# A change to a kernel

A Trainium2 kernel in raw Bass. Each change is traced through the code before it is run; then its result is given, and at the end why.

## The inputs

From the reference program:

~~~python
D_MODEL = 1024
BATCH = 1
SEQ = 256
DEPTH = 1
DEC_BATCH = 1
DEC_SEQ = 1024
PAST_LEN = 256
GRID_W = 64
EPS = 1e-6
D_HY = 512
HY_SHORT = 3
N_BANDS = 8
FILT_EMB = 1 + 2 * N_BANDS
FILT_HID = 64
DECAY_SLOW = -math.log(1e-2) / 1.5
DECAY_FAST = -math.log(1e-2) / 0.3
D_FN = 512
N_FN_GROUPS = 4
FN_GROUP = D_FN // N_FN_GROUPS
D_RG = 1024
N_RG_BLOCKS = 8
RG_BLOCK = D_RG // N_RG_BLOCKS
RG_CONV = 4
RG_C = 8.0
D_FF = -(-8 * D_MODEL // (3 * 256)) * 256
D_IN = 3 * D_HY + D_FN + 2 * D_RG + 3 * D_MODEL
SPLITS = (3 * D_HY, 3 * D_HY + D_FN, 3 * D_HY + D_FN + D_RG, 3 * D_HY + D_FN + 2 * D_RG)
kernel_name = 'hybrid_hyena_fnet_rglru_prefix_step'
_drawn_inputs = setup_inputs
def setup_inputs(seed: int = 0) -> dict:
    key = jax.random.key(seed)
    ks = iter(jax.random.split(key, 48))
    def nrm(shape, scale):
        return jax.random.normal(next(ks), shape, jnp.float32) * scale
    D = D_MODEL
    lam_u = jax.random.uniform(next(ks), (DEPTH, 2, D_RG), jnp.float32, 0.9, 0.999)
    return {
        'x_prompt': nrm((BATCH, SEQ, D), 1.0),
        'x_sample': nrm((DEC_BATCH, DEC_SEQ, D), 1.0),
        'c': nrm((DEC_BATCH, D), 1.0),
        'state_rglru': nrm((DEC_BATCH, DEPTH, 2, D_RG), 0.5),
        'c_ctx': nrm((D,), 1.0),
        'norm1_g': 1.0 + nrm((DEPTH, D), 0.02),
        'norm2_g': 1.0 + nrm((DEPTH, D), 0.02),
        'w_ada': nrm((DEPTH, D, 6 * D), 0.5 * D ** -0.5),
        'b_ada': nrm((DEPTH, 6 * D), 0.01),
        'w_in': nrm((DEPTH, D, D_IN), D ** -0.5),
        'hy_conv_w': nrm((DEPTH, HY_SHORT, 3 * D_HY), HY_SHORT ** -0.5),
        'hy_conv_b': nrm((DEPTH, 3 * D_HY), 0.01),
        'hy_f_w1': nrm((DEPTH, FILT_EMB, FILT_HID), FILT_EMB ** -0.5),
        'hy_f_b1': nrm((DEPTH, FILT_HID), 0.1),
        'hy_f_w2': nrm((DEPTH, FILT_HID, FILT_HID), FILT_HID ** -0.5),
        'hy_f_b2': nrm((DEPTH, FILT_HID), 0.1),
        'hy_f_w3': nrm((DEPTH, FILT_HID, 4 * D_HY), FILT_HID ** -0.5),
        'hy_f_freq': 1.0 + nrm((DEPTH, FILT_HID), 0.1),
        'hy_bias': nrm((DEPTH, 2, D_HY), 0.1),
        'w_a': nrm((DEPTH, D_HY, D), D_HY ** -0.5),
        'w_b': nrm((DEPTH, D_FN, D), D_FN ** -0.5),
        'rg_conv_w': nrm((DEPTH, RG_CONV, D_RG), RG_CONV ** -0.5),
        'rg_conv_b': nrm((DEPTH, D_RG), 0.01),
        'rg_wr': nrm((DEPTH, 2, N_RG_BLOCKS, RG_BLOCK, RG_BLOCK), RG_BLOCK ** -0.5),
        'rg_br': nrm((DEPTH, 2, D_RG), 0.01),
        'rg_wi': nrm((DEPTH, 2, N_RG_BLOCKS, RG_BLOCK, RG_BLOCK), RG_BLOCK ** -0.5),
        'rg_bi': nrm((DEPTH, 2, D_RG), 0.01),
        'rg_lam': jnp.log(lam_u) - jnp.log1p(-lam_u),
        'w_c': nrm((DEPTH, D_RG, D), D_RG ** -0.5),
        'w_o': nrm((DEPTH, D, D), D ** -0.5),
        'w_gu': nrm((DEPTH, D, 2 * D_FF), D ** -0.5),
        'w_down': nrm((DEPTH, D_FF, D), D_FF ** -0.5),
        'final_g': 1.0 + nrm((D,), 0.02),
    }
def setup_inputs(seed=0):
    import zlib
    import numpy as np
    out = dict(_drawn_inputs(seed))
    spreads = {}
    factors = {'state_rglru': 8.0,
     'norm1_g': 3.687,
     'norm2_g': 8.0,
     'rg_br': 29.325,
     'rg_bi': 26.166,
     'final_g': 7.554,
     'rg_conv_b': 6.258}
    for name, (base, spread) in spreads.items():
        noise = np.random.default_rng([zlib.crc32(name.encode()), seed]).standard_normal(out[name].shape)
        drawn = base * np.exp(spread * noise) if base else spread * noise
        out[name] = __import__('jax').numpy.asarray(drawn.astype(out[name].dtype))
    for name, factor in factors.items():
        out[name] = (out[name] * factor).astype(out[name].dtype)
    return out
~~~

## The kernel

This version passes the check below. Parts that the changes do not touch are left out, as marked.

~~~python
import math
from contextlib import ExitStack
import numpy as np
import concourse.bass as bass
from concourse import mybir
F32 = mybir.dt.float32
F32R = mybir.dt.float32r
ALU = mybir.AluOpType
ACT = mybir.ActivationFunctionType
AX_X = mybir.AxisListType.X
P = 128
D = 1024
KD = D // P
LAT, CTX = 1024, 256
T = LAT + CTX
NL, NC = LAT // P, CTX // P
NT = NL + NC
PIECES = [(0, 512, 0), (512, 1024, 0), (1024, 1280, 1)]
SEQS = [(0, LAT, 0), (LAT, T, 1)]
D_HY = 512
CH = D_HY // P
# ... lines 22 to 36 left out
MIX_BANKS = 5
# ... lines 38 to 43 left out
R_CONV, R_CONVB, R_BR, R_BI, R_ST = 512, 516, 517, 519, 521
# ... lines 45 to 47 left out
L2_TILE0 = TILES_L1
# ... lines 49 to 139 left out
        for out, terms, first in ((w[i], terms_w, None), (x[i], terms_x, temp(12 + s))):
            sums.append((out, [(a, c) for a, c in terms if abs(c) > 1e-9], first))
    for k in range(4):
        for out, terms, first in sums:
# ... lines 144 to 155 left out
class Chain:
    def __init__(self, eng, sem):
        self.eng, self.sem, self.n = eng, sem, 0
# ... lines 159 to 167 left out
    def add(self, ins):
        ins.then_inc(self.sem, 1)
        self.n += 1
    def settle(self):
        if self.n:
            self.eng.wait_ge(self.sem, self.n)
    def restart(self):
        self.settle()
        if self.n:
            self.eng.sem_clear(self.sem)
        self.n = 0
# ... lines 179 to 181 left out
    def add(self, out, a, b):
        self.chain.loose(self.dve.tensor_tensor(out, a, b, ALU.add))
# ... lines 184 to 191 left out
class MixUnits:
# ... lines 193 to 196 left out
    def bank(self, j):
        return j % MIX_BANKS
    def nth(self, it, j):
        b = j % MIX_BANKS
        return it * self.uses(b) + (self.base[b] + j // MIX_BANKS)
    def after(self, passes):
        return [self.base[b] + passes * self.uses(b) for b in range(MIX_BANKS)]
def places(buf, width, first=0):
# ... lines 205 to 234 left out
def build_program(nc, dr):
    ctx = ExitStack()
    with ctx:
        def sem(name):
            return ctx.enter_context(nc.semaphore(name))
        def sb(stack, name, shape, dt=F32):
            return stack.enter_context(nc.sbuf_tensor(name, shape, dt))
# ... lines 242 to 244 left out
        st = ExitStack()
# ... lines 246 to 262 left out
        sp_w = sb(ctx, "sp_w", [P, 6, 2 * KD])
# ... lines 264 to 277 left out
        st = ExitStack()
# ... lines 279 to 281 left out
        rstd_ctx = x_sq[1][:, LAT:T]
# ... lines 283 to 290 left out
        st = ExitStack()
# ... lines 292 to 299 left out
        ss_k = sb(st, "ss_k", [P, 2, P])
        taps_sq_b = kstage[:, 0:2 * NT, :]
        st.close()
# ... lines 303 to 314 stand in the diff
        fn_ch = sb(st, "fn_ch", [P, 4, P])
        fn_t = sb(st, "fn_t", [P, NT, 2, P])
        fn_u = sb(st, "fn_u", [P, NT, P])
# ... lines 318 to 320 left out
        fn_y = fn_u[:, :, :].rearrange("p n c -> p (n c)")
        fn_tmp = fn_c[:, :, :, :].rearrange("p n d c -> p (n d) c")
        st = ExitStack()
# ... lines 324 to 341 left out
        st = ExitStack()
# ... lines 343 to 352 left out
        wo_first.append(sb(early, "wo_first1", [P, D], F32R))
# ... lines 354 to 362 left out
        st = ExitStack()
# ... lines 364 to 367 left out
        st = ExitStack()
        wf_hi = list(w_hi) + [sb(st, f"wf_hi{s}", [P, D], F32R) for s in range(2, 6)]
        wf_lo = list(w_lo) + [sb(st, f"wf_lo{s}", [P, D], F32R) for s in range(2, 6)]
        last = ExitStack()
# ... lines 372 to 386 left out
        rpack_in = [sem(f"rpack_in{s}") for s in range(2)]
        fn_const_in, fn_in, hy_const_in = sem("fn_const_in"), sem("fn_in"), sem("hy_const_in")
# ... lines 389 to 392 left out
        k_stored, zc_stored = sem("k_stored"), sem("zc_stored")
        zb_stored, za_stored, gate_stored = sem("zb_stored"), sem("za_stored"), sem("gate_stored")
# ... lines 395 to 399 left out
        mix_free = [sem(f"mix_free{b}") for b in range(MIX_BANKS)]
# ... lines 401 to 405 left out
        csilu_set = sem("csilu_set")
        arg_ready = sem("arg_ready")
        sin_ready = sem("sin_ready")
# ... lines 409 to 415 stand in the diff
        f_bias_set = sem("f_bias_set")
        u_ready, hi_ready, h_ready = sem("u_ready"), sem("hi_ready"), sem("h_ready")
        u_act = sem("u_act")
# ... lines 419 to 421 left out
        ss_ready = sem("ss_ready")
        fa_ready = sem("fa_ready")
        k_ready = sem("k_ready")
# ... lines 425 to 431 stand in the diff
        z_ready = sem("z_ready")
        zhi_ready, z_split = sem("zhi_ready"), sem("z_split")
# ... lines 434 to 446 left out
        FILT_UNIT = (0, 1, 2, 4, 5, 6)
        SQUARES_UNIT = 3
        ROW_UNIT = tuple(range(7, 7 + 2 * ROWS_FIRST, 2))
# ... lines 450 to 454 left out
        u2 = MixUnits(u1_last.after(1), 12 + 5 + 3 + 12)
        RG_UNIT, FN1_UNIT, FN2_UNIT = (0, 12 + 5 + 3), 12, 12 + 5
        u3 = MixUnits(u2.after(KD // 2), 2 * (3 + 6 + 5))
        out_base = u3.after(CH)
# ... lines 459 to 468 left out
        def raw_z(n):
# ... lines 470 to 473 left out
            slot, nth = n % 2, 1 if n < 2 else n // 2
            return zraw[slot], zraw_in[slot], 16 * nth, 0 if n < 2 else n - 1
        use0 = OUT_TILE0 + 1
        LAST_INVERSE = (u3.bank(14 + 13), u3.nth(CH - 1, 14 + 13) + 1)
# ... lines 478 to 486 left out
        def _(sp):
            def load_tile(t, slot):
                sp.dma_start(w_raw[slot][:], stream[t]).then_inc(raw_in[slot], 16)
            def load_ahead(t, slot):
                sp.wait_ge(split_done, t + 1)
                load_tile(t + 2, slot)
# ... lines 493 to 507 left out
            sp.wait_ge(ada_row_ready, 1)
            for g in range(2):
# ... lines 510 to 515 stand in the diff
                sp.dma_start(decay[:], dr["decay"][i]).then_inc(decay_in, 16)
            def l1_pass(i, last):
                load_ahead(2 * i, 0)
# ... lines 519 to 522 left out
                sp.dma_start(dr["hy_s"][2 * i], hout[0][:]).then_inc(hy_stored[0], 16)
                load_ahead(2 * i + 1, 1)
# ... lines 525 to 529 left out
                sp.dma_start(dr["hy_s"][2 * i + 1], hout[1][:]).then_inc(hy_stored[1], 16)
# ... lines 531 to 533 left out
            with sp.Fori(0, 7) as i:
                l1_pass(i, False)
            l1_pass(7, True)
            sp.wait_ge(mod_ready, ROWS_FIRST + 8)
            sp.wait_ge(k_stored, 16 * 9)
# ... lines 539 to 572 stand in the diff
                    sp.wait_ge(z_split, splits)
                sp.dma_start(buf[:], src).then_inc(loaded, 16)
            def load_side(n, src):
# ... lines 576 to 581 left out
            z_src = [dr["zb_s"][c] for c in range(4)] + [dr["zc_s"][n] for n in range(8)] + \
# ... lines 583 to 585 left out
            def l3_pass(c, last):
                t = 6 * c + L3_TILE0
                for order in range(2):
                    load_ahead(t + 3 * order, 3 * order % 2)
                    sp.wait_ge(z_ready, 2 * c + (order + 1))
                    sp.dma_start(x_b[:], dr["hy_s"][c + (4 + 4 * order)]).then_inc(xg_in, 16)
                    sp.dma_start(hy_k[:], dr["k_s"][c + 4 * order]).then_inc(k_in, 16)
                    if order == 1 and not last:
                        sp.dma_start(v_b[:], dr["hy_s"][c + 1]).then_inc(v_in, 16)
                    if order == 1 and last:
                        load_z(2, dr["zb_s"][2])
                        load_z(3, dr["zb_s"][3])
                    for g in range(3):
                        j = 3 * order + g
                        if g:
                            load_ahead(t + j, j % 2)
# ... lines 602 to 604 left out
                        if last and order == 1 and g == 1:
                            sp.wait_ge(y_ready, 4 * CH)
                            for n in range(2):
                                load_z(n, dr["zb_s"][n])
# ... lines 609 to 615 left out
            l3_pass(CH - 1, True)
            sp.wait_ge(za_stored, 16 * (1 + CH))
            sp.wait_ge(gate_stored, 16 * (1 + TILES_L3))
            for n in range(4, 12):
# ... lines 620 to 622 left out
                if n % 2:
                    load_ahead(OUT_TILE0 + (n - 5) // 2, (n - 5) // 2 % 2)
            for n in range(12, 16):
                load_z(n, z_src[n])
            for n in range(8):
                load_side(8 + n, gate_src[8 + n])
                load_ahead(OUT_TILE0 + 4 + n, n % 2)
            for n in range(8):
                load_side(16 + n, gate_src[16 + n])
                if n % 2:
                    load_ahead(OUT_TILE0 + 12 + n // 2, n // 2 % 2)
            for m in range(KD):
                sp.wait_ge(m_split, m + 1)
                sp.dma_start(x1[:, m, :], dr["x"][m]).then_inc(x_loaded[m], 16)
                load_ahead(OUT_TILE0 + 16 + m, m % 2)
            sp.dma_start(ident_end[:], dr["ident"]).then_inc(ident_again, 16)
            with sp.Fori(0, FFN_STEPS * FFN_TILES // 2 - 1) as m:
                load_ahead(2 * m + MIX_TILES, 0)
                load_ahead(2 * m + (MIX_TILES + 1), 1)
# ... lines 642 to 649 left out
        def _(pool):
            nc.gpsimd.memset(csilu[:, :, 2:QUAD], 0.0).then_inc(csilu_set, 1)
            nc.gpsimd.memset(ones[:], 1.0).then_inc(consts_set, 1)
            nc.gpsimd.memset(eps[:], EPS).then_inc(consts_set, 1)
# ... lines 654 to 659 stand in the diff
                nc.gpsimd.tensor_tensor(hi[:], w_raw[slot % 2][:], zero_col[:].to_broadcast([P, D]),
                                        ALU.add).then_inc(pool_step, 1)
                pool.wait_ge(pool_step, t + 1)
# ... lines 663 to 666 left out
            with pool.Fori(1, OUT_TILE0 // 2 + 1) as m:
# ... lines 668 to 683 left out
            with pool.Fori(1, FFN_STEPS) as s:
# ... lines 685 to 690 left out
        def _(pe):
            mm = nc.tensor.matmul
            def split_product(out, w_pair, x_pair, first, last):
                mm(out, w_pair[0], x_pair[0], start=first, stop=False)
# ... lines 695 to 711 left out
            def mix_unit(units, it, j):
                b = units.bank(j)
                pe.wait_ge(mix_free[b], units.nth(it, j))
                return mix(b), mix_done[b]
            def ada_row_unit(units, it, j, slots, loads):
                out, done = mix_unit(units, it, j)
                for n, slot in enumerate(slots):
                    pe.wait_ge(ada_in[slot], loads)
# ... lines 720 to 770 left out
            def taps_units(units, it, j0, loads):
                pe.wait_ge(w3_in, loads)
# ... lines 773 to 825 left out
            def fnet_tokens(c):
                for j in range(5):
                    pe.wait_ge(mix_free[u2.bank(FN1_UNIT + j)], u2.nth(c, FN1_UNIT + j) + 1)
# ... lines 829 to 835 left out
            with pe.Fori(0, KD // 2) as m:
                for s in range(2):
# ... lines 838 to 842 left out
                    pe.wait_ge(xr_ready, n + 2)
                    pe.wait_ge(rpack_in[s], 16 * m + 16)
# ... lines 845 to 894 left out
            def branch_product(other, nth, ws, xs, cols):
                bank0, done, free = (3, other_done, other_free) if other else (0, proj_done, proj_free)
                for b, (a, e, _) in enumerate(PIECES):
                    pe.wait_ge(free[b], nth if other else nth + use0)
# ... lines 899 to 915 left out
            for b in range(3):
                pe.wait_ge(mix_free[b], out_base[b])
# ... lines 918 to 924 left out
            def norm2_sum(p):
# ... lines 926 to 929 left out
                pe.wait_ge(mix_free[b], out_base[b])
# ... lines 931 to 953 left out
            pe.wait_ge(mix_free[4], out_base[4])
# ... lines 955 to 1033 left out
        def _(act):
            own = Chain(act, act_step)
            fn = nc.scalar.activation
            def take_mix(units, it, j):
                b = units.bank(j)
                act.wait_ge(mix_done[b], units.nth(it, j) + 1)
                return mix(b), mix_free[b]
            def mix_taken(units, it, j):
                act.wait_ge(mix_free[units.bank(j)], units.nth(it, j) + 1)
# ... lines 1043 to 1047 left out
            def take_filter(layer):
# ... lines 1049 to 1052 left out
                for j, (a, e, _) in enumerate(PIECES):
                    src, free = take_mix(u_setup, 0, FILT_UNIT[3 * layer + j])
                    fn(arg[0:rows, a:e], src[0:rows, 0:e - a], ACT.Identity, bias=f_bias[0:rows, layer:layer + 1],
                       scale=f_vec[0:rows, 2:3]).then_inc(free, 1)
            for k in range(KD):
                act.wait_ge(x_loaded[k], 16)
                if k >= 3:
                    act.wait_ge(x_sq_summed, k - 2)
                fn((x_sq[k % 2] if k else x_sq_sum)[:], x_in[:, k, :], ACT.Square).then_inc(sq_ready, 1)
                if k == 1:
# ... lines 1063 to 1071 stand in the diff
            take_filter(1)
            act.wait_ge(consts_set, 3)
            for r in range(ROWS_FIRST):
                src, free = take_mix(u_setup, 0, ROW_UNIT[r])
                act.wait_ge(mod_ready, r)
                own(fn(ada_row[:, :], src[:, :], ACT.Copy))
                act.sem_inc(free, 1)
                act.sem_inc(ada_row_ready, 1)
                if r == 0:
                    src, free = take_mix(u_setup, 0, SQUARES_UNIT)
                    own(fn(rstd_col[:, :], src[:, 0:2 * NT], ACT.Sqrt, bias=eps[:, 0:1], scale=1.0 / D))
                    act.sem_inc(free, 1)
                    act.sem_inc(rms_ready, 1)
# ... lines 1085 to 1087 left out
            def round_normed(p, u_at, shift_chunk, made, rounded):
                a, e, seq = PIECES[p]
                for k in range(KD):
                    act.wait_ge(made, KD * p + k + 1)
                    fn(h_hi[:, k, a:e], u_at(k, a, e), ACT.Identity,
                       bias=mod[:, shift_chunk + k, seq:seq + 1]).then_inc(rounded, 1)
# ... lines 1094 to 1096 left out
            for p, (a, e, seq) in enumerate(PIECES):
                for k in range(KD):
                    n = KD * p + k
                    if U_BY_ACT[n]:
                        if n >= 2:
                            act.wait_ge(h_ready, n - 1)
                        fn(u_t[n % 2][:, 0:e - a], x_in[:, k, a:e], ACT.Identity, bias=mod[:, k, seq:seq + 1],
                           scale=norm_a[:, k, seq:seq + 1]).then_inc(u_act, 1)
                    if p < 2:
                        fn(h_hi[:, k, a:e], x_in[:, k, a:e], ACT.Identity, bias=mod[:, k, seq:seq + 1],
                           scale=norm_a[:, k, seq:seq + 1]).then_inc(hi_ready, 1)
                    else:
                        act.wait_ge(u_ready, u_made(n, False))
                        fn(h_hi[:, k, a:e], u_t[n % 2][:, 0:e - a], ACT.Identity,
                           bias=mod[:, k, seq:seq + 1]).then_inc(hi_ready, 1)
# ... lines 1112 to 1122 left out
            def into_padded(use, dst):
                for b, (a, e, seq) in enumerate(PIECES):
                    src, free = take_proj(use, b)
                    at = PAD_CTX if seq else PAD_LAT + a
                    fn(dst[:, at:at + e - a], src[:, 0:e - a], ACT.Copy).then_inc(free, 1)
# ... lines 1128 to 1131 left out
            def take_k(units, it, unit, j, imag):
                src, free = take_mix(units, it, unit)
                base = FH * imag + 4 * j
                fn(kstage[:, base:base + 4, :].rearrange("p a c -> p (a c)"), src, ACT.Copy).then_inc(free, 1)
            def l1_pass(i, units, it, last):
                conv_base(2 * i, 0)
                src, free = take_mix(units, it, 0)
                act.wait_ge(mod_ready, i + ROWS_FIRST)
                own(fn(ada_row[:, :], src[:, :], ACT.Copy))
                act.sem_inc(free, 1)
                act.sem_inc(ada_row_ready, 1)
# ... lines 1143 to 1146 left out
                src, free = take_mix(units, it, 4)
                fn(k_root[:, bass.ds(i, 1), :], src[:, 0:4].unsqueeze(1), ACT.Sqrt, bias=eps[:, 0:1]).then_inc(free, 1)
# ... lines 1149 to 1152 left out
                act.sem_inc(k_ready, 1)
                if not last:
                    taps_squares(i + 1)
                own.restart()
            taps_squares(0)
            with act.Fori(0, 7) as i:
# ... lines 1159 to 1162 left out
            def take_fnet_channels(c):
                for j in range(5):
                    src, free = take_mix(u2, c, FN1_UNIT + j)
                    fn(fn_c[:, 2 * j:2 * j + 2, :, :].rearrange("p a b c -> p (a b c)"), src[:, 0:512],
                       ACT.Copy).then_inc(free, 1)
            def take_fnet_tokens(c):
                for j in range(3):
                    src, free = take_mix(u2, c, FN2_UNIT + j)
                    if j < 2:
                        dst = fn_y[:, 0:LAT].rearrange("p (f k) -> p k f", k=NL)[:, 4 * j:4 * j + 4, :]
                        src = src[:, 0:512].rearrange("p (k f) -> p k f", k=4)
                    else:
                        for q in range(2):
                            mix_taken(u2, c, FN2_UNIT + q)
                        dst = fn_y[:, LAT:T].rearrange("p (f k) -> p k f", k=NC)
                        src = src[:, 0:256].rearrange("p (k f) -> p k f", k=2)
                    fn(dst, src, ACT.Copy).then_inc(free, 1)
            with act.Fori(0, KD // 2) as m:
                for s in range(2):
                    n = 2 * m + s
                    act.wait_ge(xr_ready, n + 1)
# ... lines 1184 to 1199 stand in the diff
                           bias=rpack[s][:, bias:bias + 1]).then_inc(free, 1)
# ... lines 1201 to 1206 stand in the diff
                        fn(r_b[d][:], a_b[d][:], ACT.Square).then_inc(a2_ready, 1)
                    for d in range(2):
                        act.wait_ge(m2_ready, 2 * n + (d + 1))
                        fn(r_b[d][:], r_b[d][:], ACT.Sqrt).then_inc(root_ready, 1)
                    if s == 0:
                        take_fnet_channels(m)
                    own.restart()
# ... lines 1214 to 1218 left out
            def l3_pass(c, last):
                for order in range(2):
                    j0 = 14 * order
                    def gate(g, pieces=(0, 1, 2)):
                        n = 3 * order + g
                        act.wait_ge(gate_stored, 96 * c + 16 * (n + 1))
                        for b in pieces:
                            a, e, _ = PIECES[b]
                            src, free = take_proj(6 * c + (L3_TILE0 + 1 + n), b)
                            fn(g_st[:, a:e], src[:, 0:e - a], ACT.Sigmoid).then_inc(free, 1)
                    if order == 0:
                        act.wait_ge(xr_ready, 1 + KD)
# ... lines 1231 to 1233 left out
                    for j in range(3):
                        src, free = take_mix(u3, c, j0 + j)
                        w = min(4, NT - 4 * j)
                        fn(ztok[:, 4 * j:4 * j + w, :].rearrange("p a c -> p (a c)"), src[:, 0:w * P],
                           ACT.Copy).then_inc(free, 1)
                    gate(1, (0, 1))
                    for j in range(6):
                        at = BLOCKS[j // 2][1]
                        src, free = take_mix(u3, c, j0 + 3 + j)
                        part = hy_z[:, FH:2 * FH, :] if j % 2 else hy_z[:, 0:FH, :]
                        fn(part[:, at, :], src[:].rearrange("p (a c) -> p a c", a=4), ACT.Copy).then_inc(free, 1)
                    gate(1, (2,))
                    src, free = take_mix(u3, c, j0 + 9)
                    fn(hy_y[:, 16:20, :].rearrange("p a c -> p (a c)"), src[:], ACT.Copy).then_inc(free, 1)
                    by_pair = hy_y[:, :, :].rearrange("p (f b) c -> p f (b c)", b=2)
                    for j, pair in enumerate(PAIRS):
# ... lines 1250 to 1254 left out
                        src, free = take_mix(u3, c, j0 + 10 + j)
                        fn(by_pair[:, at:at + 3:2, :], src[:].rearrange("p (a x) -> p a x", a=2),
                           ACT.Copy).then_inc(free, 1)
# ... lines 1258 to 1277 left out
            def norm2_root(p):
# ... lines 1279 to 1281 left out
                fn(mix(b)[:, 0:e - a], mix(b)[:, 0:e - a], ACT.Sqrt, bias=eps[:, 0:1],
                   scale=1.0 / D).then_inc(mix_free[b], 1)
            def norm2_round(p, k):
                a, e, seq = PIECES[p]
                act.wait_ge(u2_ready, KD * p + k + 1)
                fn(h_hi[:, k, a:e], norm2_u(k, a, e), ACT.Identity,
                   bias=mod[:, 3 * KD + k, seq:seq + 1]).then_inc(h2_hi, 1)
# ... lines 1289 to 1385 left out
        def _(dve):
            own = Chain(dve, dve_step)
            bf = Butterfly(dve, own)
            tt, ts, stt = nc.vector.tensor_tensor, nc.vector.tensor_scalar, nc.vector.scalar_tensor_tensor
            def take_mix(units, it, j):
                b = units.bank(j)
                dve.wait_ge(mix_done[b], units.nth(it, j) + 1)
                return mix(b), mix_free[b]
            def mix_taken(units, it, j):
                dve.wait_ge(mix_free[units.bank(j)], units.nth(it, j) + 1)
            def proj_taken(use):
                for b in range(3):
                    dve.wait_ge(proj_free[b], use + 1)
            dve.wait_ge(filt_in, 32)
            ts(f_bias[:, :], f_vec[:, 0:2], f_vec[:, 2:3], None, ALU.mult).then_inc(f_bias_set, 1)
            def sum_square(k):
# ... lines 1402 to 1404 left out
                tt(x_sq_sum[:], x_sq_sum[:], x_sq[k % 2][:], ALU.add).then_inc(x_sq_summed, 1)
# ... lines 1406 to 1415 left out
            def softplus(part):
                w = [sp_w[:, n, :] for n in range(6)]
                if part == 0:
                    dve.wait_ge(vec_in, 16)
                    lam = vec[:, V_LAM:V_LAM + 16]
                    own(ts(w[0], lam, -1.0, None, ALU.mult))
                    own(tt(w[1], lam, w[0], ALU.min))
# ... lines 1423 to 1429 stand in the diff
                    own(ts(sp_pos[:], w[5], 0.0, None, ALU.is_equal))
# ... lines 1431 to 1437 stand in the diff
                    own(tt(w[4], w[4], w[0], ALU.add))
                    own(ts(sp_pos[:], w[4], RG_C, None, ALU.mult))
                    own(ts(sp_neg[:], w[4], -RG_C, None, ALU.mult))
# ... lines 1441 to 1452 left out
            tt(rstd_diag[:, :, :], ident[:, :].unsqueeze(1).to_broadcast([P, NT, P]),
               rstd_col[:, :].rearrange("p (t s) -> p t s", s=2)[:, :, 0:1].to_broadcast([P, NT, P]),
               ALU.mult).then_inc(diag_ready, 1)
            def ada_add(units, it, j, group, n):
                src, free = take_mix(units, it, j)
                tt(mod[:, bass.ds(2 * group, n), :], src[:, 0:2 * n].rearrange("p (a b) -> p a b", a=n),
                   vec[:, bass.ds(2 * group + V_BADA, n)].unsqueeze(2).to_broadcast([P, n, 2]),
                   ALU.add).then_inc(free, 1)
                dve.wait_ge(free, units.nth(it, j) + 1)
                dve.sem_inc(mod_ready, 1)
            dve.wait_ge(vec_in, 16)
            for r in range(ROWS_FIRST):
                ada_add(u_setup, 0, TURN_UNIT[r], 2 * r, 4)
                if r in (1, 2):
# ... lines 1467 to 1469 left out
                    for k in range(KD):
                        dve.wait_ge(x_loaded[k], 16)
                        own.add(tt(x_in[:, k, a:e], x_in[:, k, a:e], ps[p], ALU.mult))
                    own.settle()
                    dve.sem_inc(proj_free[p], 1)
# ... lines 1475 to 1478 left out
            def norm_piece(p, x, root, u_at, shift_chunk, made, rounded, ready):
                a, e, seq = PIECES[p]
# ... lines 1481 to 1491 left out
            dve.sem_inc(norm_ready, 1)
            for p, (a, e, seq) in enumerate(PIECES):
                for k in range(KD + 1):
                    n = KD * p + k
                    if k < KD:
                        if n >= 2:
                            dve.wait_ge(h_ready, n - 1)
                        if p < 2 and not U_BY_ACT[n]:
                            ts(u_t[n % 2][:, 0:e - a], x_in[:, k, a:e], norm_a[:, k, seq:seq + 1],
                               mod[:, k, seq:seq + 1], ALU.mult, ALU.add).then_inc(u_ready, 1)
# ... lines 1502 to 1520 left out
            def conv_sides(tile, s):
# ... lines 1522 to 1531 left out
                for b in range(3):
                    dve.sem_inc(proj_free[b], 1)
                dve.sem_inc(hy_conved, 1)
            def depthwise(out, src, taps_at, bias, count, left, last_sem):
                for a, e, seq in SEQS:
                    at = (PAD_CTX if seq else PAD_LAT) - left
                    own.add(ts(out[:, a:e], src[:, at:at + e - a], taps_at(0), bias, ALU.mult, ALU.add))
                own.settle()
                for k in range(1, count):
                    for a, e, seq in SEQS:
                        at = (PAD_CTX if seq else PAD_LAT) - left + k
                        own.add(stt(out[:, a:e], src[:, at:at + e - a], taps_at(k), out[:, a:e],
                                    ALU.mult, ALU.add))
                    own.settle()
                dve.sem_inc(last_sem, 1)
# ... lines 1547 to 1552 left out
            def make_taps(units, it, j0, loads):
                dve.wait_ge(decay_in, loads)
                for j in range(5):
                    src, free = take_mix(units, it, j0 + j)
# ... lines 1557 to 1562 left out
                    ins.then_inc(free, 1)
# ... lines 1564 to 1567 left out
                dve.sem_inc(taps_ready, 1)
            def l1_pass(i, units, it, last):
# ... lines 1570 to 1572 left out
                for j in range(3):
                    dve.wait_ge(mix_done[units.bank(1 + j)], units.nth(it, 1 + j) + 1)
                first_stage(tsum, f_a, f_t)
                dve.sem_inc(fa_ready, 1)
# ... lines 1577 to 1581 left out
                own.restart()
            def sum_squares(i):
                dve.wait_ge(taps_sq, i + 1)
                sq = taps_sq_b
                own.loose(tt(sq[:, 0:8, :], sq[:, 0:8, :], sq[:, 8:16, :], ALU.add))
                own.loose(tt(sq[:, 16:18, :], sq[:, 16:18, :], sq[:, 18:20, :], ALU.add))
                own.loose(tt(sq[:, 0:4, :], sq[:, 0:4, :], sq[:, 4:8, :], ALU.add))
                own.loose(tt(ss_k[:, 1, :], sq[:, 16, :], sq[:, 17, :], ALU.add))
                own(tt(sq[:, 0:2, :], sq[:, 0:2, :], sq[:, 2:4, :], ALU.add))
                own(tt(ss_k[:, 0, :], sq[:, 0, :], sq[:, 1, :], ALU.add))
                dve.sem_inc(ss_ready, 1)
            def even_stage():
                own(tt(tsum[:, :, :], taps[:, :, 0, :], taps[:, :, 1, :], ALU.add))
                first_stage(tsum, f_a, f_t)
                dve.sem_inc(fa_ready, 1)
            make_taps(u_taps, 0, 0, 16)
            even_stage()
            own.restart()
            with dve.Fori(0, 7) as i:
                l1_pass(i, u1, i, False)
            l1_pass(7, u1_last, 0, True)
            for a, e in ((0, PAD_LAT), (PAD_LAT + LAT, PAD_CTX), (PAD_CTX + CTX, PAD_T)):
                own(nc.vector.memset(rin[:, a:e], 0.0))
            dve.sem_inc(rin_zero, 1)
            mix_taken(u1_last, 0, 4)
            roots = k_root[:, :, :]
            own(tt(k_bias[:].rearrange("p (n s) -> p n s", s=4), roots,
                   vec[:, V_HB:V_HB + 8].unsqueeze(2).to_broadcast([P, 8, 4]), ALU.mult))
            own(nc.vector.reciprocal(k_scale[:], roots.rearrange("p n s -> p (n s)")))
            own.restart()
            def fnet_first_stage(c):
                dve.wait_ge(fn_in, 16 * c + 16)
                out = spectrum_places(fn_a)
                real_dft_even(bf, places(fn_u, P), places(fn_tmp, P), out)
                bf.add(fn_a[:, 9, :], fn_u[:, NL, :], fn_u[:, NL + 1, :])
# ... lines 1617 to 1632 stand in the diff
                        own.add(tt(i_b[d][:], i_b[d][:], xr[:], ALU.mult))
                        dve.wait_ge(a2_ready, 2 * n + (d + 1))
# ... lines 1635 to 1658 stand in the diff
                    dve.wait_ge(z_split, at)
                dve.wait_ge(zhi_ready, at + 1)
                if 4 <= n < 12:
# ... lines 1662 to 1664 left out
                tt(lo, raw_z(n)[0][:], hi.bitcast(F32), ALU.subtract).then_inc(z_split, 1)
            def l3_pass(c, last):
                for order in range(2):
# ... lines 1668 to 1674 left out
                    own.settle()
                    dve.sem_inc(hya_ready, 1)
                    real_dft_odd(bf, places(ztok, P), places(hy_y, P), spectrum)
                    own.settle()
                    dve.sem_inc(hya_ready, 1)
                    dve.wait_ge(k_in, 32 * c + 16 * (order + 1))
                    for n, (_, at) in enumerate(BLOCKS):
# ... lines 1682 to 1686 left out
                        own.add(tt(ii, im, k_im, ALU.mult))
                        own.add(tt(ir, im, k_re, ALU.mult))
                        own(tt(rr, re, k_re, ALU.mult))
                        own.add(tt(im, re, k_im, ALU.mult))
                        own.settle()
                        own.add(tt(re, rr, ii, ALU.subtract))
                        own.add(tt(im, im, ir, ALU.add))
                        own.settle()
                        if n:
                            dve.sem_inc(y_ready, 1)
# ... lines 1697 to 1720 left out
                    dve.sem_inc(z_ready, 1)
# ... lines 1722 to 1725 left out
            def take_branch(job, m):
# ... lines 1727 to 1732 left out
                if job >= 8:
                    for b in range(3):
                        dve.wait_ge(*branch_free(job, b))
                    tt(x1[:, m, :], x1[:, m, :], side[job % 2][:], ALU.add).then_inc(side_used, 1)
            def split_merged(m):
                dve.wait_ge(mhi_ready, m + 1)
                tt(h_lo[:, m, :], x1[:, m, :], h_hi[:, m, :].bitcast(F32), ALU.subtract).then_inc(m_split, 1)
# ... lines 1740 to 1757 left out
            def add_square(p, i):
# ... lines 1759 to 1762 left out
                tt(sq_sum[:, a:e], sq_sum[:, a:e], sq_o[:, a:e], ALU.add).then_inc(sq_summed, 1)
            def norm2_root(p):
                a, e, _ = PIECES[p]
                b = NORM_BANKS[p]
                dve.wait_ge(mix_free[b], out_base[b] + 1)
                own(nc.vector.reciprocal(mix(b)[:, 0:e - a], mix(b)[:, 0:e - a]))
            def norm2_part(p, k):
                a, e, seq = PIECES[p]
# ... lines 1771 to 1813 left out
            def add_square_end(p, k):
# ... lines 1815 to 1818 left out
                tt(sq_end_sum[p], sq_end_sum[p], sq_end[k % 2][:, 0:e - a], ALU.add).then_inc(sq3_summed, 1)
            def add_down(s, p, m, last=False):
                a, e, seq = PIECES[p]
# ... lines 1822 to 1931 left out
def kernel(x_prompt, x_sample, c, state_rglru, c_ctx, norm1_g, norm2_g, w_ada, b_ada, w_in,
# ... lines 1933 to 1966 left out
    rpack = np.concatenate([mats, vectors], axis=2)
# ... lines 1968 to 1991 left out
    dr = {k: nc.dram_tensor(f"in_{k}", v.shape, F32, kind="ExternalInput").ap() for k, v in arrays.items()}
    for name, shape in (("y", (P, KD, T)), ("state_out", (P, KD, 2))):
        dr[name] = nc.dram_tensor(f"out_{name}", shape, F32, kind="ExternalOutput").ap()
    for name, shape in SCRATCH:
        dr[name] = nc.dram_tensor(f"scratch_{name}", shape, F32).ap()
# ... lines 1997 to 2001 left out
~~~

## The check

Each version is built for the chip and then run in the instruction-level simulator with its race detector on. The run must end, and the outputs must be finite and agree with the reference within bounds. A version can fail by a data race, a semaphore race, a deadlock, NaN or inf, wrong values, a read of memory that it has not written, or a refusal by the build. The simulator fills memory that was never written with NaN and refuses most reads of bytes that still belong to an earlier tile. The race detector takes semaphore waits and drains, with what follows from them, as order. Queue order serves between TensorE's matmuls and transposes, except in the row-tile case below; on another engine it does not order a compute instruction's write after an earlier compute instruction's read, whatever the distance. It also counts as data races, when nothing orders them, two engines on one PSUM bank and 32-partition quadrant, reads included; two matmuls from different row tiles of one tiling mode into one bank and quadrant; and two Pool instructions in which different Q7 cores both read or both write the same 16 partitions, the cores being counted from each operand's start partition. A wait on an engine's compute instruction covers its earlier compute instructions. Most reads of SBUF or PSUM bytes last written under another tensor's name are refused, padding included.

## Change 1, to the kernel above

~~~diff
--- before.py
+++ after.py
@@ -303,12 +303,13 @@
         st = ExitStack()
         r_b, i_b, a_b = ([sb(st, f"{name}0", [P, T])] for name in ("r_b", "i_b", "a_b"))
         rin = sb(st, "rin", [P, PAD_T])
-        g_ry = sb(st, "g_ry", [P, T])
+        g_ry = [sb(st, "g_ry0", [P, T])]
         xr = sb(st, "xr", [P, T])
         rpack = [sb(st, f"rpack{s}", [P, R_ALL]) for s in range(2)]
         for buf, name in ((r_b, "r_b"), (i_b, "i_b"), (a_b, "a_b")):
             buf.append(sb(st, f"{name}1", [P, T]))
         t_b = [sb(st, f"t_b{d}", [P, T]) for d in range(2)]
+        g_ry.append(sb(st, "g_ry1", [P, T]))
         st.close()
         fwd_stack.close()
         st = ExitStack()
@@ -409,7 +410,7 @@
         ada_row_ready = sem("ada_row_ready")
         mod_ready = sem("mod_ready")
         sp_ready = sem("sp_ready")
-        sp_e, sp_l = sem("sp_e"), sem("sp_l")
+        sp_act = sem("sp_act")
         sq_ready = sem("sq_ready")
         x_sq_summed = sem("x_sq_summed")
         rms_ready, diag_ready, norm_ready = sem("rms_ready"), sem("diag_ready"), sem("norm_ready")
@@ -425,7 +426,7 @@
         xr_ready, xr_used = sem("xr_ready"), sem("xr_used")
         a2_ready = sem("a2_ready")
         m2_ready, root_ready = sem("m2_ready"), sem("root_ready")
-        zc_ready = sem("zc_ready")
+        zc_ready, scanned = sem("zc_ready"), sem("scanned")
         fna_ready = sem("fna_ready")
         hya_ready = sem("hya_ready")
         y_ready = sem("y_ready")
@@ -510,6 +511,7 @@
                 sp.dma_start(ada_w[g][:], dr["w_ada"][ADA_FIRST + g]).then_inc(ada_in[g], 16)
             for stored in (k_stored, za_stored, zb_stored, zc_stored, gate_stored, hy_stored[0], hy_stored[1]):
                 sp.sem_inc(stored, 16)
+            sp.sem_inc(zc_stored, 16)
             sp.wait_ge(h_ready, 3 * KD)
             def load_taps(i):
                 sp.dma_start(w3[:], dr["w3"][i]).then_inc(w3_in, 16)
@@ -539,34 +541,38 @@
             sp.dma_start(rpack[0][:], dr["rpack"][0]).then_inc(rpack_in[0], 16)
             sp.dma_start(fn_ch[:], dr["fn_ch"]).then_inc(fn_const_in, 16)
             sp.dma_start(fn_t[:], dr["fn_t"]).then_inc(fn_const_in, 16)
-            def l2_pair(m, last):
-                sp.wait_ge(zb_stored, 16 * m + 16)
-                sp.dma_start(fn_u[:], dr["hy_s"][m + 12]).then_inc(fn_in, 16)
-                for s in range(2):
-                    n = 2 * m + s
-                    if not (last and s):
-                        sp.wait_ge(zc_ready, n + 1)
-                        sp.dma_start(rpack[1 - s][:], dr["rpack"][n + 1]).then_inc(rpack_in[1 - s], 16)
-                    load_ahead(2 * n + L2_TILE0, 0)
-                    load_ahead(2 * n + (L2_TILE0 + 1), 1)
-                    if s == 1:
-                        sp.wait_ge(mix_free[u2.bank(FN2_UNIT + 2)], u2.nth(m, FN2_UNIT + 2) + 1)
-                        sp.dma_start(dr["zb_s"][m], fn_y).then_inc(zb_stored, 16)
-                    if last and s:
-                        sp.wait_ge(zb_stored, 16 * (1 + CH))
+            def l2_chunk(n):
+                m, s = n // 2, n % 2
+                load_ahead(2 * n + L2_TILE0, 0)
+                load_ahead(2 * n + (L2_TILE0 + 1), 1)
+                if s:
+                    sp.wait_ge(mix_free[u2.bank(FN2_UNIT + 2)], u2.nth(m, FN2_UNIT + 2) + 1)
+                    sp.dma_start(dr["zb_s"][m], fn_y).then_inc(zb_stored, 16)
+                    sp.wait_ge(zb_stored, 16 * m + 32)
+                    if n < KD - 1:
+                        sp.dma_start(fn_u[:], dr["hy_s"][m + 13]).then_inc(fn_in, 16)
+                    else:
                         sp.dma_start(ident3[:], dr["ident"]).then_inc(hy_const_in, 16)
                         sp.dma_start(fwd3[:], dr["fwd"]).then_inc(hy_const_in, 16)
                         sp.dma_start(inv[:], dr["inv"]).then_inc(hy_const_in, 16)
                         sp.dma_start(v_b[:], dr["hy_s"][0]).then_inc(v_in, 16)
-                    sp.wait_ge(zc_ready, n + 2)
-                    sp.dma_start(dr["zc_s"][n], r_b[0][:]).then_inc(zc_stored, 16)
+                if n:
+                    sp.wait_ge(zc_ready, n + 1)
+                if n < KD - 1:
+                    sp.dma_start(rpack[1 - s][:], dr["rpack"][n + 1]).then_inc(rpack_in[1 - s], 16)
+                if n:
+                    sp.wait_ge(zc_stored, 16 * n + 16)
+                    sp.dma_start(dr["zc_s"][n - 1], g_ry[1 - s][:]).then_inc(zc_stored, 16)
             for s in range(2):
                 sp.wait_ge(hy_stored[s], 16 * (1 + TILES_L1 // 2))
-            with sp.Fori(0, KD // 2 - 1) as m:
-                l2_pair(m, False)
-            l2_pair(KD // 2 - 1, True)
+            sp.dma_start(fn_u[:], dr["hy_s"][12]).then_inc(fn_in, 16)
+            for n in range(KD):
+                l2_chunk(n)
+            sp.wait_ge(zc_ready, KD + 1)
+            sp.wait_ge(zc_stored, 16 * KD + 16)
+            sp.dma_start(dr["zc_s"][KD - 1], g_ry[1][:]).then_inc(zc_stored, 16)
             sp.dma_start(dr["state_out"], fin[:]).then_inc(fin_stored, 16)
-            sp.wait_ge(zc_stored, 16 * (1 + KD))
+            sp.wait_ge(zc_stored, 16 * (2 + KD))
             def load_z(n, src):
                 buf, loaded, _, splits = raw_z(n)
                 if splits:
@@ -654,6 +660,7 @@
             nc.gpsimd.memset(zero_col[:], 0.0).then_inc(consts_set, 1)
             for ready in [hy_conved, xr_ready, zc_ready, z_ready] + f_free:
                 pool.sem_inc(ready, 1)
+            pool.sem_inc(scanned, 2)
             pool.wait_ge(consts_set, 3)
             def split(t, slot, hi, lo):
                 pool.wait_ge(raw_in[slot % 2], t * 8 + (16 - 8 * (slot % 2)))
@@ -1063,9 +1070,9 @@
                     take_filter(0)
                 if k == 3:
                     act.wait_ge(sp_ready, 1)
-                    fn(sp_w[:, 2, :], sp_w[:, 1, :], ACT.Exp).then_inc(sp_e, 1)
+                    fn(sp_w[:, 2, :], sp_w[:, 1, :], ACT.Exp).then_inc(sp_act, 1)
                     act.wait_ge(sp_ready, 2)
-                    fn(sp_w[:, 4, :], sp_w[:, 3, :], ACT.Ln).then_inc(sp_l, 1)
+                    fn(sp_w[:, 4, :], sp_w[:, 3, :], ACT.Ln).then_inc(sp_act, 1)
                 if k == KD - 3:
                     act.wait_ge(arg_ready, 1)
                     fn(h1f[:, :], arg[0:FILT_HID, :], ACT.Sin).then_inc(sin_ready, 1)
@@ -1184,16 +1191,17 @@
                     into_padded(2 * n + (L2_TILE0 + 1), rin)
                     if s == 1:
                         take_fnet_tokens(m)
-                    act.wait_ge(zc_ready, n + 1)
+                    act.wait_ge(zc_stored, 16 * n + 16)
                     for b, (a, e, _) in enumerate(PIECES):
                         src, free = take_proj(2 * n + (L2_TILE0 + 2), b)
-                        fn(g_ry[:, a:e], src[:, 0:e - a], ACT.Gelu_apprx_tanh).then_inc(free, 1)
-                    act.wait_ge(zc_stored, 16 * n + 16)
+                        fn(g_ry[s][:, a:e], src[:, 0:e - a], ACT.Gelu_apprx_tanh).then_inc(free, 1)
                     for q in range(2):
                         act.wait_ge(hy_stored[q], 16 * (1 + TILES_L1 // 2))
                     for j in range(12):
                         d, which = j // 6, j // 3 % 2
                         a, e, _ = PIECES[j % 3]
+                        if j % 6 == 0:
+                            act.wait_ge(scanned, 2 * n + (d + 1))
                         src, free = take_mix(u2, m, RG_UNIT[s] + j)
                         bias = (R_BR, R_BI)[which] + d
                         fn((r_b, i_b)[which][d][:, a:e], src[:, 0:e - a], ACT.Sigmoid,
@@ -1201,6 +1209,8 @@
                     for d in range(2):
                         for j in range(3):
                             mix_taken(u2, m, RG_UNIT[s] + 6 * d + j)
+                        if d == 0:
+                            act.wait_ge(zc_ready, n + 1)
                         own.add(fn(a_b[d][:], r_b[d][:], ACT.Exp, scale=sp_neg[:, bass.ds(2 * n + d, 1)]))
                         own.add(fn(t_b[d][:], r_b[d][:], ACT.Tanh, scale=sp_pos[:, bass.ds(2 * n + d, 1)]))
                         own.settle()
@@ -1423,7 +1433,7 @@
                     own(ts(w[0], w[0], 0.0, None, ALU.max))
                     dve.sem_inc(sp_ready, 1)
                 if part == 1:
-                    dve.wait_ge(sp_e, 1)
+                    dve.wait_ge(sp_act, 1)
                     own(ts(w[3], w[2], 1.0, None, ALU.add))
                     dve.sem_inc(sp_ready, 1)
                     own(ts(w[5], w[3], 1.0, None, ALU.subtract))
@@ -1431,7 +1441,7 @@
                     own(tt(w[5], w[5], sp_pos[:], ALU.add))
                     own(nc.vector.reciprocal(w[5], w[5]))
                 if part == 2:
-                    dve.wait_ge(sp_l, 1)
+                    dve.wait_ge(sp_act, 2)
                     own(tt(w[4], w[4], sp_pos[:], ALU.add))
                     own(tt(w[4], w[4], w[5], ALU.mult))
                     own(tt(w[4], w[4], w[2], ALU.mult))
@@ -1617,16 +1627,28 @@
                 bf.sub(fn_a[:, 10, :], fn_u[:, NL, :], fn_u[:, NL + 1, :])
                 own.settle()
                 dve.sem_inc(fna_ready, 1)
-            with dve.Fori(0, KD // 2) as m:
+            def conv_chunk(n, s, loads):
+                proj_taken(2 * n + (L2_TILE0 + 1))
+                dve.wait_ge(rpack_in[s], loads)
+                depthwise(xr, rin, lambda k: rpack[s][:, R_CONV + k:R_CONV + k + 1],
+                          rpack[s][:, R_CONVB:R_CONVB + 1], 4, 2, xr_ready)
+            def scan_part(n, s, d):
+                dve.wait_ge(root_ready, 2 * n + (d + 1))
+                first = LAT if d == 0 else T - 1
+                own(nc.vector.memset(r_b[d][:, first:first + 1], 1.0))
+                own(tt(i_b[d][:], r_b[d][:], i_b[d][:], ALU.mult))
+                for a, e, seq in SEQS:
+                    step = slice(a, e) if d == 0 else (slice(e - 1, a - 1, -1) if a else slice(e - 1, None, -1))
+                    start = 0.0 if seq else rpack[s][:, R_ST + d:R_ST + d + 1]
+                    own.add(nc.vector.tensor_tensor_scan(t_b[d][:, step], a_b[d][:, step], i_b[d][:, step],
+                                                         start, ALU.mult, ALU.add))
+                own.settle()
+                dve.sem_inc(scanned, 1)
+            def l2_pair(m, last):
                 for s in range(2):
                     n = 2 * m + s
-                    proj_taken(2 * n + (L2_TILE0 + 1))
-                    dve.wait_ge(rpack_in[s], 16 * m + 16)
-                    pack = rpack[s]
-                    depthwise(xr, rin, lambda k: pack[:, R_CONV + k:R_CONV + k + 1],
-                              pack[:, R_CONVB:R_CONVB + 1], 4, 2, xr_ready)
-                    if s == 0:
-                        fnet_first_stage(m)
+                    if s and not last:
+                        fnet_first_stage(m + 1)
                     for d in range(2):
                         for j in range(3):
                             mix_taken(u2, m, RG_UNIT[s] + 6 * d + 3 + j)
@@ -1635,24 +1657,24 @@
                         stt(r_b[d][:], r_b[d][:], 1.0, t_b[d][:], ALU.add, ALU.mult).then_inc(m2_ready, 1)
                     own.settle()
                     dve.sem_inc(xr_used, 1)
-                    for d in range(2):
-                        dve.wait_ge(root_ready, 2 * n + (d + 1))
-                        first = LAT if d == 0 else T - 1
-                        own(nc.vector.memset(r_b[d][:, first:first + 1], 1.0))
-                        own(tt(i_b[d][:], r_b[d][:], i_b[d][:], ALU.mult))
-                        for a, e, seq in SEQS:
-                            step = slice(a, e) if d == 0 else (slice(e - 1, a - 1, -1) if a else slice(e - 1, None, -1))
-                            start = 0.0 if seq else pack[:, R_ST + d:R_ST + d + 1]
-                            own.add(nc.vector.tensor_tensor_scan(t_b[d][:, step], a_b[d][:, step], i_b[d][:, step],
-                                                                 start, ALU.mult, ALU.add))
-                    own.settle()
+                    scan_part(n, s, 0)
+                    if not (last and s):
+                        conv_chunk(n + 1, 1 - s, 16 * m + 16 * (s + 1))
+                    scan_part(n, s, 1)
                     own.add(nc.vector.tensor_copy(fin[:, bass.ds(n, 1), 0], t_b[0][:, T - 1:T]))
                     own.add(nc.vector.tensor_copy(fin[:, bass.ds(n, 1), 1], t_b[1][:, LAT:LAT + 1]))
-                    own(tt(r_b[0][:], t_b[0][:], t_b[1][:], ALU.add))
+                    own.settle()
+                    own(tt(t_b[0][:], t_b[0][:], t_b[1][:], ALU.add))
                     proj_taken(2 * n + (L2_TILE0 + 2))
-                    own(tt(r_b[0][:], r_b[0][:], g_ry[:], ALU.mult))
+                    own(tt(g_ry[s][:], t_b[0][:], g_ry[s][:], ALU.mult))
                     dve.sem_inc(zc_ready, 1)
                     own.restart()
+            conv_chunk(0, 0, 16)
+            fnet_first_stage(0)
+            own.restart()
+            with dve.Fori(0, KD // 2 - 1) as m:
+                l2_pair(m, False)
+            l2_pair(KD // 2 - 1, True)
             def split_z(n):
                 at = Z_ORDER.index(n)
                 if n == 3:
~~~

### Trace

1. Hunks in order.
- SBUF: `g_ry` becomes two tiles; `g_ry1` is allocated last, after `t_b1`.
- Semaphores: `sp_e`, `sp_l` merge into `sp_act`; `scanned` is new.
- SP: `zc_stored` gets 16 more at the start. `l2_pair` becomes an unrolled `l2_chunk`; `fn_u` is prefetched; the `zc_s` store comes from `g_ry` one chunk later; the final wait is 16*(2+KD).
- Pool: `scanned` starts at 2.
- ACT: Exp/Ln increment `sp_act`; Gelu waits on `zc_stored`, writing `g_ry[s]`; gates wait on `scanned`; `a_b`/`t_b` wait on `zc_ready`.
- DVE: `sp_act` waits; `conv_chunk`, `scan_part` and a new `l2_pair` with conv n+1 between the two scans and the FFT stage a chunk ahead; the sum goes to `t_b[0]`, the product to `g_ry[s]`.

2. `sp_act`. Could Ln meet DVE's wait for 1? Ln follows `act.wait_ge(sp_ready, 2)`, and DVE raises that only after its wait for 1 and the add into `w[3]`. Exp alone meets 1, and Ln makes 2. The semaphore total is unchanged, one removed and one added.

3. `scanned` counts. Pool gives 2; chunk n adds 2. ACT chunk n waits 2n+1, then 2n+2. At n=0 that is 1 and 2, from Pool. At n=1, 3 and 4: scan 0 and scan 1 of chunk 0. At n=7, 15 and 16: chunk 6's scans. Could DVE's increment arrive before Pool's? Chunk 0's scan needs gates that ACT writes after its own wait, so no. Each `scan_part` settles before the increment, so `r_b[d]` and `i_b[d]` are no longer read; the sum no longer uses `r_b[0]`.

4. `a_b` and `t_b`. Their last readers in chunk n-1 are the scans, the `fin` copies and the final sum. ACT waits `zc_ready, n + 1` once, at d=0, which also covers d=1. Pool gives 1 and each chunk 1, so n+1 means chunk n-1 ended. Within a chunk, the scan's write to `t_b[d]` follows `root_ready`, which follows `m2_ready` from the `stt` that read `t_b[d]`. The in-place sum into `t_b[0]` comes after the added `own.settle()`, so the `fin` copies have read.

5. `xr` and `rin`. Conv n+1 overwrites `xr` during chunk n. DVE's own `i_b` multiply is settled before `xr_used`. PE's reads: the i-gates are covered by `mix_taken(... + 3 + j)`; the r-gates by `a2_ready`, since ACT squares after taking them. So both reader sets are finished. `xr_ready` is 1 from Pool, 2 after conv 0, n+2 after conv n: PE's `xr_ready, n + 2` still fits. ACT's `xr_ready, n + 1` before filling `rin` for chunk n means conv n-1 has read it. After conv 7 it is 9, as L3 expects with 1+KD.

6. `rpack`. Conv 0 waits 16 on slot 0. Pair m, s=0: slot 1, 16m+16; s=1: slot 0, 16m+32. At m=0 these are the first load of slot 1 (SP chunk 0) and the second of slot 0 (SP chunk 1). At m=3, s=0: 64 on slot 1, its fourth load. Is an old pack overwritten while read? SP in chunk n waits `zc_ready, n + 1`, so chunk n-1, the last user of that slot, has scanned with its `R_ST` column; ACT's biases and PE's weights precede that. At n=0 slot 1 has no earlier user here.

7. `g_ry` and `zc_stored`. The start value is 32; store k brings 48+16k. Gelu in chunk n must follow the store of n-2, that is 32+16(n-1) = 16n+16, exactly the wait. At n=0 and n=1 the values 16 and 32 come from SP. At n=7 it is 128, store 5. SP waits the same value before storing n-1, so stores do not overlap; the last waits 144 and the end 160 = 16*10. The product is settled before `zc_ready`, and the store of n-1 waits for n+1. Both tiles are written by Gelu under their own names before DVE reads them. `g_ry1` is first written at n=1, after ACT's `hy_stored` waits of n=0. `g_ry1` adds 5120 bytes at the end; the SBUF total cannot be formed. Earlier tiles of that stack keep their addresses. The lines deciding which L3 tile overlays `g_ry1`, and any other wait on `zc_stored`, are left out.

8. FFT buffers. SP at odd n stores `fn_y`, waits `zb_stored` 16m+32, then loads `fn_u`. At m=0: 32, load hy_s[13], `fn_in` 32, which `fnet_first_stage(1)` awaits as 16*1+16. At m=2 it loads hy_s[15]; at n=7 the L3 constants. The first load, hy_s[12], follows the `hy_stored` waits. `fn_tmp` lies over `fn_c`: the store means ACT took FN2 unit 2, so PE read `fn_c`. `fn_a` was read by channel products before that.

9. A possible cycle: DVE chunk n waits for ACT's `into_padded(n+1)`. ACT between finishes the chunk n roots, needing only `m2_ready` of both directions, raised before `scan_part(n, s, 0)`. For even n it takes channels(m), whose `fna_ready` DVE raised earlier. PE's projection n+1 needs tiles that SP loaded at the start of chunk n, before its `zc_ready` wait. ACT's `scanned` and `zc_ready` waits of chunk n+1 come after the fill. So this closes.

10. A second cycle: DVE chunk 1 opens with `fnet_first_stage(1)`, awaiting SP's load, ACT's tokens(0) and PE's tokens(0). ACT takes tokens before Gelu and gates; the units number FN2 17..19, below the second gates at 20. SP reaches the load after two `load_ahead` calls, needing splits of tiles whose predecessors PE finished. No link needs DVE chunk 1. SP's later wait for `zc_ready` 2 is chunk 0, already complete.

11. The L3 constants at n=7 are now issued possibly before chunk 6's `zc_ready`; formerly that had been awaited. Of buffers only chunk 6 uses, `rpack[0]` is the one the old order freed there and this one may not. The overlay lines are left out, so no fault is shown. `own` is settled and restarted at every chunk, and before the loop, so the chain counts match.

12. Forecast: the riskiest access is conv n+1 writing `xr` while gates of chunk n could still read, closed by `dve.wait_ge(a2_ready, 2 * n + (d + 1))` with the `mix_taken` waits. Next is ACT's early gate write, closed by `scanned`. Counts fit at first, middle and last trips. What remains is the hidden overlay of `g_ry1` and its space. A pass is expected.

Verdict before the run: it passes the check (chance of passing: 83 in 100).

### Result

The version passed the check. It also gave the right result on a Trainium2 chip.

## Why change 1 passed

A near version failed with a semaphore race:

~~~text
SemaphoreRace: SP (I-207) increments semaphore 142:zc_stored from 48 to 64 and is not ordered after Activation (I-5884)'s wait for it >= 48, which can be met by SP (I-200) (incremented it to 48) and also by this update: on hardware the wait may pass after either.
~~~

From that version to this one:

~~~diff
--- before.py
+++ after.py
@@ -562,4 +562,5 @@
                     sp.dma_start(rpack[1 - s][:], dr["rpack"][n + 1]).then_inc(rpack_in[1 - s], 16)
                 if n:
+                    sp.wait_ge(zc_stored, 16 * n + 16)
                     sp.dma_start(dr["zc_s"][n - 1], g_ry[1 - s][:]).then_inc(zc_stored, 16)
             for s in range(2):
@@ -569,4 +570,5 @@
                 l2_chunk(n)
             sp.wait_ge(zc_ready, KD + 1)
+            sp.wait_ge(zc_stored, 16 * KD + 16)
             sp.dma_start(dr["zc_s"][KD - 1], g_ry[1][:]).then_inc(zc_stored, 16)
             sp.dma_start(dr["state_out"], fin[:]).then_inc(fin_stored, 16)
~~~

The easiest place to break is `zc_stored`, which now counts stores issued from two alternating tiles. SP alone raises it, with its own increments and its stores: 32 at the start, then 48+16k after store k. ACT's `act.wait_ge(zc_stored, 16 * n + 16)` guards Gelu's overwrite of `g_ry[s]`; at n=2 it wants 48, meaning that store 0 has read `g_ry[0]`.

The line that keeps this right is SP's `sp.wait_ge(zc_stored, 16 * n + 16)` before store n-1. At n=2 SP sees 48 before it issues store 1, so store 0 alone meets ACT's wait.

The near version lacks that line. Its message names ACT's wait for 48, SP I-200 reaching 48 and SP I-207 going from 48 to 64; by the values these are stores 0 and 1. `zc_ready` orders store 1 after chunk 1's product, but not after store 0's completion.

The rule comes from the message, and the Trainium skill's page "DMA: Bandwidth & Descriptors" supports it: two DMAs in flight on one semaphore can fill a count with increments of the later one. On a chip, Gelu could then overwrite `g_ry[0]` while store 0 still reads it; the near version on a chip is not run.

Another new risk, `xr` rewritten by `conv_chunk` in chunk n while PE's gates could still read it, is held by the `mix_taken` and `a2_ready` waits.

The trace in hindsight. The forecast was right. Step 7 decided it: store k brings 48+16k, Gelu's wait is store n-2, and "SP waits the same value before storing n-1, so stores do not overlap". Recounted: 128 at n=7 is store 5, 144 is store 6, 160 the end.

One statement falls short: step 4 ends the last readers of `t_b` with the final sum, but the product `own(tt(g_ry[s][:], t_b[0][:], g_ry[s][:], ALU.mult))` reads `t_b[0]` after it. That read also precedes the `zc_ready` increment, so the step's conclusion stands.

Step 12 ranks `xr` as the riskiest access; the near run puts the fault in `zc_stored`, already closed in step 7. Steps 7 and 11 rest on left-out overlay and space lines, and steps 8 and 10 partly on left-out PE lines. The pass settles the space for `g_ry1` and, for the simulator, the overlays under it and under the constants loaded at n=7; the chip's result was right too.

To carry over. When a store is deferred so that two DMAs on one semaphore could be in flight, check that the next store is issued only after a wait for the earlier store's full count, the issuer's own or the other engine's, wherever another engine waits on that intermediate count to reuse a buffer.
